# A change to a kernel

A Trainium2 kernel in raw Bass. Each change is traced through the code before it is run; then its result is given, and at the end why.

## The inputs

From the reference program:

~~~python
D_MODEL = 1024
BATCH = 1
SEQ = 256
DEPTH = 2
GMLP_GROUPS = 8
GMLP_GROUP_DIM = 64
GMLP_WIDTH = GMLP_GROUPS * GMLP_GROUP_DIM
CHUNK = 128
MLA_HEADS = 8
QK_NOPE_DIM = 64
QK_ROPE_DIM = 32
V_HEAD_DIM = 64
Q_LORA_RANK = 384
KV_LORA_RANK = 256
QK_HEAD_DIM = QK_NOPE_DIM + QK_ROPE_DIM
MLA_WIDTH = MLA_HEADS * V_HEAD_DIM
ROPE_THETA = 10000.0
Q_BLOCK = 128
IN_SPLITS = (
    GMLP_WIDTH,
    2 * GMLP_WIDTH,
    2 * GMLP_WIDTH + Q_LORA_RANK,
    2 * GMLP_WIDTH + Q_LORA_RANK + KV_LORA_RANK,
    2 * GMLP_WIDTH + Q_LORA_RANK + KV_LORA_RANK + QK_ROPE_DIM,
    2 * GMLP_WIDTH + Q_LORA_RANK + KV_LORA_RANK + QK_ROPE_DIM + D_MODEL,
)
IN_TOTAL = 2 * GMLP_WIDTH + Q_LORA_RANK + KV_LORA_RANK + QK_ROPE_DIM + 2 * D_MODEL
DENSE_FF = 2752
N_EXPERTS = 8
TOP_K = 2
EXPERT_FF = 3584
MOE_BLOCK = 128
N_DENSE = (DEPTH + 1) // 2
N_MOE = DEPTH // 2
EPS = 1e-6
kernel_name = "hybrid_gmlp_mla_moe_block"
_drawn_inputs = setup_inputs
def setup_inputs(seed: int = 0) -> dict:
    key = jax.random.key(seed)
    ks = iter(jax.random.split(key, 32))
    L, D = DEPTH, D_MODEL
    def nrm(shape, scale):
        return jax.random.normal(next(ks), shape, jnp.float32) * scale
    return {
        "x": nrm((BATCH, SEQ, D), 1.0),
        "c": nrm((BATCH, D), 1.0),
        "positions": jnp.broadcast_to(jnp.arange(SEQ, dtype=jnp.int32)[None, :], (BATCH, SEQ)),
        "ada_w": nrm((L, D, 6 * D), D ** -0.5),
        "ada_b": nrm((L, 6 * D), 0.02),
        "norm_mix_pre": 1.0 + nrm((L, D), 0.05),
        "norm_mix_post": 1.0 + nrm((L, D), 0.05),
        "norm_ffn_pre": 1.0 + nrm((L, D), 0.05),
        "norm_ffn_post": 1.0 + nrm((L, D), 0.05),
        "w_in": nrm((L, D, IN_TOTAL), D ** -0.5),
        "gmlp_ln_g": 1.0 + nrm((L, GMLP_WIDTH), 0.05),
        "gmlp_ln_b": nrm((L, GMLP_WIDTH), 0.02),
        "gmlp_ws": nrm((L, GMLP_GROUPS, CHUNK, CHUNK), CHUNK ** -0.5),
        "gmlp_bs": 1.0 + nrm((L, GMLP_GROUPS, CHUNK), 0.02),
        "mla_q_norm": 1.0 + nrm((L, Q_LORA_RANK), 0.05),
        "mla_w_uq": nrm((L, Q_LORA_RANK, MLA_HEADS * QK_HEAD_DIM), Q_LORA_RANK ** -0.5),
        "mla_kv_norm": 1.0 + nrm((L, KV_LORA_RANK), 0.05),
        "mla_w_ukv": nrm((L, KV_LORA_RANK, MLA_HEADS * (QK_NOPE_DIM + V_HEAD_DIM)), KV_LORA_RANK ** -0.5),
        "w_branch_a": nrm((L, GMLP_WIDTH, D), GMLP_WIDTH ** -0.5),
        "w_branch_b": nrm((L, MLA_WIDTH, D), MLA_WIDTH ** -0.5),
        "w_out": nrm((L, D, D), D ** -0.5),
        "ffn_w_gate": nrm((N_DENSE, D, DENSE_FF), D ** -0.5),
        "ffn_w_up": nrm((N_DENSE, D, DENSE_FF), D ** -0.5),
        "ffn_w_down": nrm((N_DENSE, DENSE_FF, D), DENSE_FF ** -0.5),
        "moe_router": nrm((N_MOE, D, N_EXPERTS), D ** -0.5),
        "moe_router_bias": nrm((N_MOE, N_EXPERTS), 0.01),
        "moe_w1": nrm((N_MOE, N_EXPERTS, D, EXPERT_FF), D ** -0.5),
        "moe_w3": nrm((N_MOE, N_EXPERTS, D, EXPERT_FF), D ** -0.5),
        "moe_w2": nrm((N_MOE, N_EXPERTS, EXPERT_FF, D), EXPERT_FF ** -0.5),
    }
def setup_inputs(seed=0):
    import zlib
    import numpy as np
    out = dict(_drawn_inputs(seed))
    spreads = {}
    factors = {'mla_q_norm': 5.888, 'gmlp_ln_b': 2.67}
    for name, (base, spread) in spreads.items():
        noise = np.random.default_rng([zlib.crc32(name.encode()), seed]).standard_normal(out[name].shape)
        drawn = base * np.exp(spread * noise) if base else spread * noise
        out[name] = __import__('jax').numpy.asarray(drawn.astype(out[name].dtype))
    for name, factor in factors.items():
        out[name] = (out[name] * factor).astype(out[name].dtype)
    return out
~~~

## The kernel

This version passes the check below. Parts that the changes do not touch are left out, as marked.

~~~python
import itertools
from contextlib import ExitStack
import numpy as np
import concourse.bass as bass
from concourse import mybir
P = 128
D = 1024
SEQ = 256
T = SEQ // P
K = D // P
L = 2
GROUPS, GDIM = 8, 64
GW = GROUPS * GDIM
HEADS, NOPE, ROPE, VD = 8, 64, 32, 64
QKD = NOPE + ROPE
QR, KVR = 384, 256
# ... lines 17 to 29 left out
EXPERTS = 8
# ... lines 31 to 35 left out
CH = 2048
NRAW, NHIGH = 9, 5
# ... lines 38 to 43 left out
PLACES = ONCE_AT + 2
RETURN = 52
PER_ITEM = 6 * NG
PAIRED = 58
LAST_PAIR = EXPERTS * PER_ITEM - 2
# ... lines 49 to 94 left out
        at = FF_SIZES[:j].count(w)
# ... lines 96 to 113 left out
        for a, (_, _, at) in enumerate(ADA_AT):
# ... lines 115 to 118 left out
STREAM = stream()
RAW_OF = {(kind, n, q): r for r, (kind, n, q) in enumerate(STREAM)}
NR = len(STREAM)
# ... lines 122 to 124 left out
def raw_ring():
    out, free, fills, last = [], [(0, slot) for slot in range(NRAW)], [0] * PLACES, [None] * PLACES
    def fill(slot, r, by):
        out.append((slot, fills[by], last[slot], by))
        last[slot] = r
# ... lines 130 to 141 left out
    at = {slot: n for n, slot in free}
    pairs = [(max(at[a], at[b]), a, b) for a, b in PAIRS]
    for c in range(PAIRED, ITEMS * PER_ITEM, 2):
        pairs = sorted(p for p in pairs if not (p[1] > NRAW and c >= LEAVE or p[2] == NRAW and c >= EXPERTS * PER_ITEM))
        _, a, b = pairs.pop(0)
        pairs.append((NR + c + 1 + HELD, a, b))
        fills[a] += 1
        if c == LAST_PAIR:
            fills[b] += 1
        fill(a, NR + c, a)
        fill(b, NR + c + 1, b if c == LAST_PAIR else a)
    return out
RING = raw_ring()
LAST_IN = [max(r for r, place in enumerate(RING) if place[0] == slot) for slot in range(PLACES)]
def paired(c):
    return c >= PAIRED and c != LAST_PAIR
GATES = [(l, v) for l, v in ADA if v in (G_M, G_F)]
def spot(kind, g, half=1):
    if kind == "w2":
# ... lines 161 to 164 left out
def item_order():
    out = []
    for g in range(NG):
        out += [(spot(kind, g, 0), kind, g) for kind in ("w1", "w3")]
        if g:
            out.append((spot("w2", g - 1, 0), "w2", g - 1))
# ... lines 171 to 176 stand in the diff
UNITS_ALL = EXPERTS * NG
TINY = EXPERTS - 1
TINY_CAP = P // 4
# ... lines 180 to 186 stand in the diff
        small = n in SMALL_AT
        item, g = divmod(at[small], NG)
        out.append(((SMALL_ITEMS if small else LARGE_ITEMS)[item], g))
        at[small] += 1
# ... lines 191 to 195 left out
SMALL = [i in SMALL_ITEMS for i, _ in UNITS]
# ... lines 197 to 199 left out
PREP_OF = {i: p for p, i in enumerate(PREPS)}
# ... lines 201 to 204 left out
FINISHED = {i: f + 1 for f, i in enumerate(FINISH)}
FINISH_AT = {FINAL[i] + 2: i for i in FINISH}
CLEAR_AT = PREP_AT[END][1] + 1
ROWS_OUT = {}
for _n in range(UNITS_ALL):
    if _n in FINISH_AT:
        ROWS_OUT[FINISH_AT[_n]] = 16 * (len(ROWS_OUT) + 1)
    if _n == CLEAR_AT:
        ROWS_OUT[END] = 16 * (len(ROWS_OUT) + 1)
ALL_ROWS = max(ROWS_OUT.values())
# ... lines 215 to 218 left out
def unit_chunk(n, kind, half):
    if kind == "w2":
        n += 1
    return max(6 * n - 2, 0) + {"w1": 0, "w3": 2, "w2": 4 if n < UNITS_ALL else 0}[kind] + half
# ... lines 223 to 234 left out
CQ_BANK, KR_BANK, V_BANK, U_BANK = (0, 5), (1, 6), (2, 3), (4, 7)
# ... lines 236 to 245 left out
def build(nc, A, out):
    with ExitStack() as ctx:
        def sb(name, shape, dt=f32):
            return ctx.enter_context(nc.sbuf_tensor(name, shape, dt))
        def sem(name):
            return ctx.enter_context(nc.semaphore(name))
# ... lines 252 to 261 left out
        r4 = sb("r4", [P, 4 * 512])
        r57 = sb("r57", [P, CH])
        r5, r7 = r57[:, 0:D], r57[:, D:CH]
# ... lines 265 to 277 left out
        AB = sb("scale_shift", [P, 2 * L, 2, K])
        ident = sb("ident", [P, P])
        ones = sb("ones", [P, P])
        before = sb("before", [P, P])
# ... lines 282 to 286 left out
        ms, rstd = sb("mean_sq", [P, 4]), sb("rstd", [P, 4])
# ... lines 288 to 311 left out
        ps = ctx.enter_context(nc.psum_tensor("ps", [P, 8, 512], f32))
        y_sb = r2[:, :].rearrange("p (t d) -> p t d", t=T)
# ... lines 314 to 317 left out
        scratch = r3[:, 0:T * D].rearrange("p (t d) -> p t d", t=T)
# ... lines 319 to 326 left out
        S = r4[:, :].rearrange("p (u s) -> p u s", u=4)
# ... lines 328 to 332 left out
        y_exp = r6[:, 0:T * D].rearrange("p (t d) -> p t d", t=T)
# ... lines 334 to 337 left out
        gate_f = r7
# ... lines 339 to 393 left out
        def raw_of(r, e=CH):
            slot = RING[r][0]
            if slot >= ONCE_AT:
                return (r3, r57)[slot - ONCE_AT][:, 0:e]
            if slot == HIDDEN_AT:
                return b_whole[1].rearrange("p k s -> p (k s)")[:, 0:e]
            if slot >= TURNED_AT:
                return hT_raw[slot - TURNED_AT][:, 0:e]
            if slot >= HIGH_AT:
                return hi_raw[:, slot - HIGH_AT, 0:e]
            return raw[:, row_of(slot), 0:e] if slot <= NRAW else r6[:, (slot - NRAW - 1) * CH:(slot - NRAW - 1) * CH + e]
# ... lines 405 to 409 left out
        def wait_emptied(engine, r):
            if r >= NR:
                engine.wait_ge(used, NW + r - NR + 1)
# ... lines 413 to 422 left out
        def wait_full(engine, r):
            _, fill, _, by = RING[r]
            engine.wait_ge(raw_full[by], 16 * (fill + (NRAW <= by < ONCE_AT)))
# ... lines 426 to 434 left out
        def col(at, n=1):
# ... lines 436 to 442 left out
        raw_full = [sem(f"raw_full{i}") for i in range(NRAW)] + early_in + half_in + second_in[:1] + [sem(f"once_full{i}") for i in range(2)]
# ... lines 444 to 454 left out
        var_ready, rstd_ready = sem("var_ready"), sem("rstd_ready")
        sq_done, diag_ready, xt_full = (sem(n) for n in ("sq_done", "diag_ready", "xt_full"))
# ... lines 457 to 473 left out
        m_gt, m_gtc, m_silu, m_hb, m_t, m_hh, m_h = (sem(n) for n in ("m_gt", "m_gtc", "m_silu", "m_hb", "m_t", "m_hh", "m_h"))
        m_yc, m_sc, m_acc, m_y0 = sem("m_yc"), sem("m_sc"), sem("m_acc"), sem("m_y0")
        first_hot, idx_full, idx_ready = sem("first_hot"), sem("idx_full"), sem("idx_ready")
        xr_full, xr_act, xr_dve = sem("xr_full"), sem("xr_act"), sem("xr_dve")
        bw_ready, bw_full, ov_ready, hot0_ready, x0_act = (sem(n) for n in ("bw_ready", "bw_full", "ov_ready", "hot0_ready", "x0_act"))
# ... lines 479 to 485 stand in the diff
        o_done, out_done = sem("o_done"), sem("out_done")
        v_step, v_loop, v_rows = sem("v_step"), sem("v_loop"), sem("v_rows")
        p_step = sem("p_step")
        block = ctx.enter_context(nc.Block())
        @block.sync
        def _(sp):
            sp.dma_start(c_row, A["c"]).then_inc(c_in, 16)
            for t in range(T):
                sp.dma_start(x[:, t, :], A["x"][0, t * P:(t + 1) * P, :]).then_inc(x_in[t], 16)
            def slot_free(r):
                slot, _, before_, _ = RING[r]
                if before_ is not None:
                    wait_emptied(sp, before_)
                elif slot == NRAW:
                    sp.wait_ge(brT_full, T * L)
                elif slot == NRAW + 1 or slot >= ONCE_AT:
                    sp.wait_ge(o_full, T * L)
                elif slot == NRAW + 2:
                    sp.wait_ge(mt_full, 4 * L)
                elif slot == HIDDEN_AT:
                    sp.wait_ge(used, CHUNK["m1.ab3"] + 1)
                elif slot >= TURNED_AT:
                    sp.wait_ge(used, CHUNK["m1.wo3"] + 1)
                elif slot >= HIGH_AT:
                    sp.wait_ge(used, max(s for s in range(PLAIN, NW) if (s - PLAIN) % NHIGH == slot - HIGH_AT) + 1)
            def early_load(s):
                _, t, (a, b), _ = WEIGHTS[s]
                sp.dma_start(early[s], A[t][a, b]).then_inc(early_in[s], 16)
            def first_pair(kk, arrived):
                for s in range(2):
                    _, t, (a, b), e = WEIGHTS[s]
                    at = slice(kk * e // 2, (kk + 1) * e // 2)
                    sp.dma_start(early[s][:, at], A[t][a, b][:, at]).then_inc(arrived[s], 16)
            for r, (kind, n, q) in enumerate(STREAM):
                slot_free(r)
                if kind == "first" and q < 2:
                    sp.dma_start(raw_of(r)[:, 0:D], A["w_first"][q, :, 0:D]).then_inc(half_in[q], 16)
                    sp.dma_start(raw_of(r)[:, D:CH], A["w_first"][q, :, D:CH]).then_inc(raw_full[q], 16)
                    if q == 0:
                        sp.dma_start(cols[:, :], A["cols"]).then_inc(consts_in, 16)
                    first_pair(q, (early_in, second_in)[q])
                    continue
                if kind == "first":
                    src, e = A["w_first"][q], CH
                elif kind == "ada":
                    l, v = ADA[n]
                    src, e = A["w_ada"][l, v, q], CH
                else:
                    _, t, (a, b), e = WEIGHTS[n]
                    src = A[t][a, b]
                sp.dma_start(raw_of(r, e), src).then_inc(raw_full[RING[r][0]], 16)
                if kind == "first":
                    early_load(q)
            def moe_load(c, kind, e, g):
                src = A["moe_" + kind]
                src = src[e, g] if isinstance(e, int) else src[bass.ds(e, 1), g, :, :].rearrange("e p n -> p (e n)")
                if paired(c):
                    sp.wait_ge(used, NW + max(RING[NR + c + half][2] for half in range(2)) - NR + 1)
                    sp.dma_start(pair_of(NR + c), src).then_inc(raw_full[RING[NR + c][3]], 16)
                    return
# ... lines 546 to 552 stand in the diff
                    i, g = UNITS[n]
                    moe_load(unit_chunk(n, kind, 0), kind, expert[i], g)
            def item_loads(i, e):
                for c, kind, g in item_order() + LAST:
                    moe_load(i * PER_ITEM + c, kind, e, g)
            for n, (i, g) in enumerate(UNITS):
                if g == 0 and i:
                    sp.wait_ge(experts_ready, 1)
                    expert[i] = sp.value_load(info[0:1, i:i + 1], min_val=0, max_val=EXPERTS - 1)
                unit_loads(n, ("w1", "w3"))
                if n:
# ... lines 564 to 570 stand in the diff
            sp.wait_ge(route_ready, 1)
            spare = sp.value_load(info[0:1, ITEMS:ITEMS + 1], min_val=0, max_val=SPARE)
            store(0)
            with sp.If(spare > 0):
                for i in range(EXPERTS, ITEMS):
                    with sp.If(spare > i - EXPERTS):
                        item_loads(i, sp.value_load(info[0:1, i:i + 1], min_val=0, max_val=EXPERTS - 1))
                store(1)
                sp.wait_ge(out_done, 128)
            sp.wait_ge(out_done, 64)
        @block.gpsimd
        def _(pool):
# ... lines 583 to 590 left out
            def take_gate(g, dst, s):
                pool.wait_ge(gate_out, 16 * (g + 1))
                pool.dma_start(dst[:, :], gate_rows[g:g + 1].rearrange("o p k -> o (p k)").to_broadcast([P, D])).then_inc(s, 16)
# ... lines 594 to 598 left out
            pool.memset(ident[:, :], 0.0).then_inc(p_step, 1)
# ... lines 600 to 625 left out
            def link(ins):
                steps[0] += 1
                ins.then_inc(p_step, 1)
                pool.wait_ge(p_step, steps[0])
# ... lines 630 to 704 left out
            def scatter_rows(i):
                f = FINISHED[i]
                pool.wait_ge(m_yc, f)
                small = i in SMALL_ITEMS
                if ROWS_OUT[i] > 16:
                    pool.wait_ge(rows_out, ROWS_OUT[i] - 16)
                parts = P // small_cap(i) if small else 1
                pool.indirect_dma_start(out={1: rows_y, 2: half_rows_y, 4: quarter_rows_y}[parts],
                                        out_offset=bass.IndirectOffsetOnAxis(ap=yidx[:, i:i + 1], axis=0),
                                        in_=y_rows[small][:, 0:D // parts], in_offset=None,
                                        bounds_check=K_TOP * SEQ * parts - 1, oob_is_err=False).then_inc(rows_out, 16)
            def clear_rows(i):
# ... lines 717 to 719 left out
                pool.wait_ge(rows_out, ROWS_OUT[i] - 16)
                pool.indirect_dma_start(out=half_rows_y, out_offset=bass.IndirectOffsetOnAxis(ap=yidx[:, i:i + 1], axis=0),
                                        in_=no_rows, in_offset=None,
                                        bounds_check=2 * K_TOP * SEQ - 1, oob_is_err=False).then_inc(rows_out, 16)
            for n in range(UNITS_ALL):
                if n in FINISH_AT:
                    scatter_rows(FINISH_AT[n])
                if n == CLEAR_AT:
# ... lines 728 to 739 stand in the diff
                for c, dst in enumerate((y_exp[:, t, :], y_second[t][:, :])):
                    at = K_TOP * t + c
                    pool.indirect_dma_start(out=dst, out_offset=None, in_=rows_y[0:K_TOP * SEQ],
                                            in_offset=bass.IndirectOffsetOnAxis(ap=final_row[:, at:at + 1], axis=0),
                                            bounds_check=K_TOP * SEQ - 1, oob_is_err=False).then_inc(y_in, 16)
        @block.scalar
        def _(act):
            done = [PLAIN]
            def hi_part(s):
# ... lines 749 to 753 left out
                act.activation(high_of(s, e), raw_of(r, e), ACT.Copy).then_inc(hi_done, 1)
# ... lines 755 to 760 left out
            def moe_hi(*chunks):
                for c in chunks:
                    if c in SPLIT_NO:
                        r, s = NR + c, split_at(c)
                        wait_full(act, r)
                        act.wait_ge(used, split_used(s - NHIGH))
                        act.activation(high_of(s), raw_of(r), ACT.Copy).then_inc(hi_done, 1)
            def item_hi(i, lo_c, hi_c):
                moe_hi(*range(i * PER_ITEM + lo_c, i * PER_ITEM + hi_c))
            roots, sums = [0], [0]
            def std(acc, at):
                roots[0] += 1
                act.wait_ge(var_ready, roots[0])
                act.wait_ge(sq_done, sums[0])
                act.activation(rstd[:, at:at + 1], acc[:, 1:2], ACT.Sqrt, bias=acc[:, 0:1]).then_inc(rstd_ready, 1)
            def root(n, at=0):
                roots[0] += 1
                act.wait_ge(var_ready, roots[0])
                act.activation(rstd[:, at:at + n], ms[:, at:at + n], ACT.Sqrt).then_inc(rstd_ready, 1)
# ... lines 780 to 783 left out
            def square_half(dst, src, half, acc):
                act.activation(dst, src, ACT.Square, scale=D ** -0.5, accum_out=acc[:, half:half + 1]).then_inc(sq_done, 1)
# ... lines 786 to 803 left out
            def h_high(m, t, b):
                k0 = 2 * b
                if b == 2:
                    act.wait_ge(xt_full, 4 * m + 2 * t + 2)
                    for k in (k0, k0 + 1):
                        a = act.activation(hf[:, k, t * P:(t + 1) * P], ps[:, X_BANK[t] + 1, (k - 4) * P:(k - 3) * P], ACT.Identity,
                                           scale=AB[:, m, 0, k:k + 1], bias=AB[:, m, 1, k:k + 1])
# ... lines 811 to 828 left out
            def h_first(k):
# ... lines 830 to 832 left out
                act.activation(h0[:, k, :], ps[:, X_FIRST[b], (k % 2) * SEQ:(k % 2 + 1) * SEQ], ACT.Identity,
                               scale=AB[:, 0, 0, k:k + 1], bias=AB[:, 0, 1, k:k + 1]).then_inc(hf_ready, 1)
# ... lines 835 to 843 left out
            def mixer(l):
# ... lines 845 to 871 left out
                for kk in range(LATC):
                    act.wait_ge(latT_full, 3 * l + kk // 2 + 1)
                    at = COL_QN + l * QC + kk if kk < QC else COL_KVN + l * KC + kk - QC
                    act.activation(bTh[:, kk, :], ps[:, [5, 6, 0][kk // 2], (kk % 2) * SEQ:(kk % 2 + 1) * SEQ],
                                   ACT.Identity, scale=col(at)).then_inc(latTh_ready, 1)
# ... lines 877 to 903 left out
                def exps(u):
                    heads, keys = (4, P) if u < 2 else (2, SEQ)
                    act.wait_ge(nmx_ready, 6 * l + UNIT_AT[u] + 1)
                    for h in range(heads):
                        m = act.activation(S[:, u % 4, h * keys:(h + 1) * keys], S[:, u % 4, h * keys:(h + 1) * keys],
                                           ACT.Exp, bias=nmx[:, u, h:h + 1], scale=QKD ** -0.5,
                                           accum_out=psum_p[:, u, h:h + 1])
# ... lines 911 to 1005 left out
            act.activation(r4[:, 1024:1024 + T * EXPERTS], r4[:, 1024:1024 + T * EXPERTS], ACT.Exp).then_inc(ex_done, 1)
            def first_scaled(h):
                act.wait_ge(m_gath, h + 1)
                for kk in (2, 3):
                    k = 4 * h + kk
                    m = act.activation(x_small(0)[:, k, :], ps[:, GATHER_BANK[k // 2], (k % 2) * P:(k % 2) * P + HALF_CAP], ACT.Identity,
                                       scale=AB[:, 3, 0, k:k + 1], bias=AB[:, 3, 1, k:k + 1])
                m.then_inc(x0_act, 1)
            def rows_scaled(i, h):
# ... lines 1015 to 1023 left out
                for kk in range(4):
                    k = 4 * h + kk
                    cap = small_cap(i) if small else P
                    m = act.activation(x_small(i)[:, k, 0:cap] if small else x_staged[:, k, :],
                                       ps[:, 3, kk * P:kk * P + cap], ACT.Identity,
                                       scale=AB[:, 3, 0, k:k + 1], bias=AB[:, 3, 1, k:k + 1])
                m.then_inc(m_xf, 1)
            def rows_hi(i, h):
# ... lines 1032 to 1035 left out
                else:
                    act.wait_ge(used, NW + max(LAST_IN[TURNED_AT:HIDDEN_AT]) - NR + 1)
# ... lines 1038 to 1049 left out
            def weighted_y(i):
                small, before_ = i in SMALL_ITEMS, same_kind_before(FINISH, i)
                act.wait_ge(used, NW + unit_chunk(FINAL[i], "w2", 1) + 1)
                if before_ is not None:
                    act.wait_ge(rows_out, ROWS_OUT[before_])
                if small:
                    w = D * small_cap(i) // P
                    act.activation(y_rows[True][:, 0:w], ps[:, 6, 0:w], ACT.Identity, scale=held[:, i, 2:3]).then_inc(m_yc, 1)
                else:
                    act.activation(y_rows[False].rearrange("p (c s) -> p c s", c=2), ps[:, 4:6, :], ACT.Identity,
                                   scale=held[:, i, 2:3]).then_inc(m_yc, 1)
            def up_done(n, kind):
                act.wait_ge(used, NW + unit_chunk(n, kind, 1) + 1)
            def unit(n):
# ... lines 1064 to 1082 left out
                if (i, g) == (END, 3):
                    act.wait_ge(m_gt, 1)
                    act.activation(r4[:, 512:512 + SEQ], ps[:, 3, 0:SEQ], ACT.Copy).then_inc(m_gtc, 1)
# ... lines 1086 to 1101 left out
            def spare_item(i):
# ... lines 1103 to 1109 left out
                for g in range(NG):
# ... lines 1111 to 1116 left out
                    if g == 3:
                        act.wait_ge(m_gt, i - (EXPERTS - 2))
                        act.activation(r4[:, 512:512 + SEQ], ps[:, 7, 0:SEQ], ACT.Copy).then_inc(m_gtc, 1)
# ... lines 1120 to 1123 left out
            def last_y():
                act.wait_ge(rows_out, ROWS_OUT[LARGE_ITEMS[-1]])
                act.wait_ge(used, NW + EXPERTS * PER_ITEM)
                act.activation(r5[:, 0:512], ps[:, 6, :], ACT.Copy).then_inc(m_yc, 1)
            def drain(i):
                act.wait_ge(m_y0, i - (EXPERTS - 1))
                act.activation(r5[:, 0:512], ps[:, 4, :], ACT.Copy).then_inc(m_yc, 1)
                act.wait_ge(used, i * PER_ITEM + (NW + PER_ITEM))
                act.activation(r5[:, 512:1024], ps[:, 5, :], ACT.Copy).then_inc(m_yc, 1)
            def y_half(q):
                act.activation(scratch[:, q // 2, (q % 2) * 512:(q % 2 + 1) * 512], y_exp[:, q // 2, (q % 2) * 512:(q % 2 + 1) * 512],
                               ACT.Square, scale=D ** -0.5, accum_out=ms[:, q:q + 1]).then_inc(sq_done, 1)
            for h in range(2):
                first_scaled(h)
            for n in range(UNITS_ALL):
                unit(n)
# ... lines 1140 to 1147 stand in the diff
            spare = act.value_load(info[0:1, ITEMS:ITEMS + 1], min_val=0, max_val=SPARE)
            with act.If(spare > 0):
                for i in range(EXPERTS, ITEMS):
                    with act.If(spare > i - EXPERTS):
# ... lines 1152 to 1154 left out
                for q in range(4):
                    y_half(q)
# ... lines 1157 to 1159 left out
        def _(dve):
            steps = [0]
            def link(ins):
                steps[0] += 1
                ins.then_inc(v_step, 1)
                dve.wait_ge(v_step, steps[0])
            done = [PLAIN]
            def ada_quarter(a, q):
# ... lines 1168 to 1170 left out
                for kk in range(2):
                    w = raw_of(r)[:, kk * D:(kk + 1) * D]
                    k = 2 * q + kk
                    m = dve.scalar_tensor_tensor(w, w, 1.0, cbc[:, :], ALU.mult, ALU.mult, accum_out=av[:, k:k + 1])
# ... lines 1175 to 1221 left out
            def lo_part(s):
                r, e = RAW_OF["w", s, 0], WEIGHTS[s][3]
                dve.wait_ge(hi_done, s - PLAIN + 1)
                dve.tensor_tensor(low_of(r, e), raw_of(r, e), high_of(s, e).bitcast(f32), ALU.subtract).then_inc(raw_done, 1)
# ... lines 1226 to 1233 left out
            roots = [0]
            def root(n):
                link(dve.tensor_scalar(ms[:, 0:n], ms[:, 0:n], EPS, None, ALU.add))
                dve.reciprocal(ms[:, 0:n], ms[:, 0:n]).then_inc(var_ready, 1)
                roots[0] += 1
                dve.wait_ge(rstd_ready, roots[0])
            def mean_square(src, scratch, at, width):
                return dve.scalar_tensor_tensor(scratch, src, 1.0 / width, src, ALU.mult, ALU.mult, accum_out=ms[:, at:at + 1])
            def moe_lo(*chunks):
                for c in chunks:
                    if c in SPLIT_NO:
                        r, s = NR + c, split_at(c)
                        dve.wait_ge(hi_done, s - PLAIN + 1)
                        dve.tensor_tensor(low_of(r), raw_of(r), high_of(s).bitcast(f32), ALU.subtract).then_inc(raw_done, 1)
            def item_lo(i, lo_c, hi_c):
                moe_lo(*range(i * PER_ITEM + lo_c, i * PER_ITEM + hi_c))
            squares = [0]
            def diagonal(t):
                dve.tensor_scalar(diag[:, t, :], ident[:, :], rstd[:, T + t:T + t + 1], None, ALU.mult).then_inc(diag_ready, 1)
# ... lines 1253 to 1267 left out
            def guard(acc):
                squares[0] += 2
                dve.wait_ge(sq_done, squares[0] - 1)
# ... lines 1271 to 1274 left out
            def mixed(n, t, last, gate):
                if t:
                    dve.wait_ge(used, CHUNK[last] + 1)
# ... lines 1278 to 1290 left out
            def residual(n, t):
                dve.wait_ge(rstd_ready, roots[0])
# ... lines 1293 to 1295 left out
            def turned(t):
                guard(msx[:, t, :])
                dve.wait_ge(rstd_ready, roots[0])
# ... lines 1299 to 1301 left out
                else:
                    for half in range(2):
                        at = slice(half * 512, (half + 1) * 512)
                        dve.tensor_scalar(y_sb[:, t, at], x[:, t, at], rstd[:, T + t:T + t + 1], None, ALU.mult).then_inc(xs_ready, 1)
            def turnover(n, last, gate, arrived, l):
# ... lines 1307 to 1315 left out
                dve.wait_ge(rstd_ready, roots[0])
# ... lines 1317 to 1335 left out
            for t in range(T):
                dve.wait_ge(x_in[t], 16)
                dve.scalar_tensor_tensor(y_sb[:, t, :], x[:, t, :], 1.0 / D, x[:, t, :], ALU.mult, ALU.mult,
                                         accum_out=msx[:, t, 1:2]).then_inc(x_squared, 1)
# ... lines 1340 to 1541 left out
            dve.wait_ge(rstd_ready, roots[0])
# ... lines 1543 to 1550 left out
            dve.wait_ge(rstd_ready, roots[0])
# ... lines 1552 to 1687 left out
            def hidden(n):
                dve.wait_ge(m_silu, n + 1)
                dve.wait_ge(used, NW + unit_chunk(n, "w3", 1) + 1)
# ... lines 1691 to 1697 left out
            def small_hidden(n):
                dve.wait_ge(m_silu, n + 1)
                dve.wait_ge(used, NW + unit_chunk(n, "w3", 1) + 1)
                w = up_width(n)
                dve.tensor_tensor(h_small[:, 0:w], h_small[:, 0:w], ps[:, 1, 0:w], ALU.mult).then_inc(m_sm, 1)
# ... lines 1703 to 1711 left out
            def add_y(i, q, bank=7):
                ya = y_exp[:, q // 2, (q % 2) * 512:(q % 2 + 1) * 512]
                if q == 0 and i >= EXPERTS:
                    dve.wait_ge(m_acc, (i - (EXPERTS - 1)) * 4)
                dve.wait_ge(m_sc, (i - (EXPERTS - 1)) * 4 + q + 1)
                dve.tensor_tensor(ya, ya, ps[:, bank, :], ALU.add).then_inc(m_acc, 1)
            def written_rows():
# ... lines 1719 to 1721 left out
                for t in range(T):
                    for c in range(K_TOP):
                        at = slice(K_TOP * t + c, K_TOP * t + c + 1)
                        link(dve.scalar_tensor_tensor(ex[:, t, :], rank[:, t, :], float(c), lg[:, t, :], ALU.is_equal, ALU.mult,
                                                      accum_out=there[:, at]))
# ... lines 1727 to 1795 left out
            def drain(i):
                for q in range(4):
                    add_y(i, q, DRAIN[q])
                dve.wait_ge(m_acc, (i - (EXPERTS - 1)) * 4 + 4)
                dve.memset(small[:, 0:1], 0.0)
            def y_inverse(t):
                squares[0] += 2
                dve.wait_ge(sq_done, squares[0])
                link(dve.scalar_tensor_tensor(ms[:, 2 * t:2 * t + 1], ms[:, 2 * t:2 * t + 1], EPS, ms[:, 2 * t + 1:2 * t + 2],
                                              ALU.add, ALU.add))
                dve.reciprocal(ms[:, t:t + 1], ms[:, 2 * t:2 * t + 1]).then_inc(var_ready, 1)
                roots[0] += 1
            def gated(t):
                return dve.tensor_tensor(y_sb[:, t, :], y_exp[:, t, :], gate_f[:, :], ALU.mult)
            def last_residual(t):
                for half in range(2):
                    at = slice(half * 512, (half + 1) * 512)
                    dve.scalar_tensor_tensor(o_sb[:, t, at], y_sb[:, t, at], rstd[:, t:t + 1], x[:, t, at],
                                             ALU.mult, ALU.add).then_inc(o_done, 1)
            first_x()
            for n in range(UNITS_ALL):
                unit(n)
            dve.wait_ge(y_in, 16 * T * K_TOP)
            for t in range(T):
# ... lines 1820 to 1839 stand in the diff
                        drain(i)
                dve.memset(small[:, 1:2], 0.0).then_inc(sum_ready, 1)
                gated(0)
                link(gated(1))
# ... lines 1844 to 1851 stand in the diff
                pe.matmul(o, wh, mh, start=first, stop=False)
                pe.matmul(o, wh, ml, start=False, stop=False)
                return pe.matmul(o, wl, mh, start=False, stop=last)
            def chunk(name):
# ... lines 1856 to 1868 left out
            def scaled_turn(m):
                for k in range(K):
                    if k % 4 == 0:
                        pe.wait_ge(xs_ready, 1 + 2 * (m - 1) + k // 4 + 1)
                    a = pe.transpose(ps[:, X_BANK[1] + k // 4, (k % 4) * P:(k % 4 + 1) * P], y_sb[:, 1, k * P:(k + 1) * P], ident[:, :])
# ... lines 1874 to 1893 left out
            def block_products(k):
                pe.wait_ge(hf_ready, k + 1)
                parts = (("ck", QR + KVR + ROPE, ((CQ_BANK, 0, QR), (KR_BANK, QR, KVR + ROPE))), ("v", GW, ((V_BANK, 0, GW),)))
# ... lines 1897 to 2268 left out
            def gather(i, part, bank=7):
                for kk in range(4):
                    k = 4 * part + kk
                    for t in range(T):
                        m = pe.matmul(ps[:, bank, kk * P:(kk + 1) * P], x[:, t, k * P:(k + 1) * P], r4[:, t * P:(t + 1) * P],
                                      start=(t == 0), stop=(t == T - 1))
                m.then_inc(m_gath, 1)
            def slot_rows(i):
# ... lines 2277 to 2284 left out
                for t in range(T):
                    m = pe.matmul(ps[:, 4 if p < 3 else 3, 0:4], r4[:, 512 + t * P:512 + (t + 1) * P], vals[:, t, :], start=(t == 0), stop=(t == T - 1))
                m.then_inc(idx_full, 1)
            def turn_rows(i, h):
# ... lines 2289 to 2292 left out
                for kk in range(4):
                    k = 4 * h + kk
                    for t in range(T):
                        m = pe.matmul(ps[:, 3, kk * P:kk * P + width], x[:, t, k * P:(k + 1) * P], r4[:, t * P:t * P + width],
                                      start=(t == 0), stop=(t == T - 1))
                m.then_inc(m_gath, 1)
            def moe_part(c):
                pe.wait_ge(raw_done, NR + SPLIT_NO[c] + 1)
                return high_of(split_at(c)), low_of(NR + c)
# ... lines 2302 to 2307 stand in the diff
                width = total * cap // P
                for q in range(P // cap):
                    m = pe.matmul(ps[q * cap:(q + 1) * cap, bank, 0:width], stationary,
                                  w[:, at + q * width:at + (q + 1) * width], start=first, stop=last)
                return m
            def small_up(n, kind):
                i, g = UNITS[n]
                for half in range(2):
                    if kind == "w1" and g == 0 and i:
                        pe.wait_ge(m_xf, 2 * PREP_OF[i] + half - 1)
                    w = whole_part(unit_chunk(n, kind, half))
# ... lines 2319 to 2325 left out
            def unit_up(n, kind):
# ... lines 2327 to 2331 left out
                for half in range(2):
                    if kind == "w1" and g == 0:
                        pe.wait_ge(m_x, 2 * (i - 1) + half + 1)
                    wh, wl = moe_part(unit_chunk(n, kind, half))
# ... lines 2336 to 2340 left out
            def unit_turn(n):
                if SMALL[n]:
                    pe.wait_ge(m_sm, N_SMALL[n + 1])
                else:
                    pe.wait_ge(m_hb, N_LARGE[n + 1])
                src = h_small if SMALL[n] else h_large
                for c in range(up_width(n) // P if SMALL[n] else 4):
                    m = pe.transpose(ps[:, 2, c * P:(c + 1) * P], src[:, c * P:(c + 1) * P], ident[:, :])
                m.then_inc(m_t, 1)
            def unit_down(n, turn_next=False):
                i, g = UNITS[n]
                small = SMALL[n]
                if g == 0:
                    before_ = same_kind_before(FINISH + [END], i)
                    if before_ is not None:
                        pe.wait_ge(m_yc, FINISHED[before_])
                    elif not small:
                        pe.wait_ge(idx_ready, 3)
# ... lines 2359 to 2366 stand in the diff
                                       g == 0 and c == 0, g == NG - 1 and c == 3)
                        m.then_inc(used, 1)
                        if turn_next and half == 0:
                            unit_turn(n + 1)
                    return
                for half in range(2):
                    wh, wl = moe_part(unit_chunk(n, "w2", half))
                    for cc, q in itertools.product(range(2), range(2)):
                        c = 2 * half + cc
                        w = slice(cc * D + q * 512, cc * D + (q + 1) * 512)
# ... lines 2377 to 2404 left out
            def spare_item(i):
# ... lines 2406 to 2417 left out
                pe.wait_ge(m_acc, (i - (EXPERTS - 1)) * 4)
# ... lines 2419 to 2436 left out
            def spare_down(i, g, turn_next=False, last=False):
                pe.wait_ge(m_h, i * NG + g + 1)
                for half in range(2):
                    wh, wl = part(i, PER_ITEM - 2 + half if g == NG - 1 else spot("w2", g, half))
                    order = [(cc, q) for cc in range(2) for q in range(2)]
                    if last and half:
                        order = [(cc, q) for q in range(2) for cc in range(2)]
                    for cc, q in order:
                        c = 2 * half + cc
                        k = 4 * (g % 2) + c
                        w = slice(cc * D + q * 512, cc * D + (q + 1) * 512)
                        m = three(ps[:, 4 + q, :], bTh[:, k, 0:P], bTl[:, k, 0:P], wh[:, w], wl[:, w],
                                  g == 0 and c == 0, g == NG - 1 and c == 3)
                        if last and half and (cc, q) == (1, 0):
# ... lines 2451 to 2454 left out
            def scatter(i, q, bank=7):
                if q and bank == 7:
                    pe.wait_ge(m_acc, (i - (EXPERTS - 1)) * 4 + q)
                m = pe.matmul(ps[:, bank, :], r4[:, 512 + (q // 2) * P:512 + (q // 2 + 1) * P], r5[:, (q % 2) * 512:(q % 2 + 1) * 512],
                              start=True, stop=True)
                m.then_inc(m_sc, 1)
            def drain(i):
                spare_down(i, NG - 1, last=True)
                pe.wait_ge(m_gtc, i - (EXPERTS - 2))
                for q in range(4):
                    if q < 2:
                        pe.wait_ge(m_yc, EXPERTS + 2 * (i - EXPERTS) + q + 1)
                    scatter(i, q, DRAIN[q])
            def last_scatter():
                pe.wait_ge(m_gtc, 1)
# ... lines 2470 to 2479 stand in the diff
            spare = pe.value_load(info[0:1, ITEMS:ITEMS + 1], min_val=0, max_val=SPARE)
            with pe.If(spare > 0):
                for i in range(EXPERTS, ITEMS):
                    with pe.If(spare > i - EXPERTS):
                        spare_item(i)
                        drain(i)
OUT_SHAPE = (1, SEQ, D)
# ... lines 2487 to 2498 left out
def lay_out(i):
    w_in = i["w_in"]
    u, v, cq, kr, ga, gb = np.split(w_in, np.cumsum([GW, GW, QR, KVR + ROPE, D]), axis=-1)
# ... lines 2502 to 2553 left out
~~~

## The check

Each version is built for the chip and then run in the instruction-level simulator with its race detector on. The run must end, and the outputs must be finite and agree with the reference within bounds. A version can fail by a data race, a semaphore race, a deadlock, NaN or inf, wrong values, a read of memory that it has not written, or a refusal by the build. The simulator fills memory that was never written with NaN and refuses most reads of bytes that still belong to an earlier tile.

## Change 1, to the kernel above

~~~diff
--- before.py
+++ after.py
@@ -171,6 +171,7 @@
     return out
 LAST = [(PER_ITEM - 2, "w2", NG - 1)]
 DRAIN = (7, 0, 1, 2)
+SUM_BANK = (3, 4, 5, 7)
 LARGE = 5
 HALF_CAP = P // 2
 K_TOP = 2
@@ -180,7 +181,7 @@
 SMALL_ITEMS = (0, 5, TINY, 6)
 LARGE_ITEMS = tuple(range(1, LARGE))
 SMALL_AT = (0, 1, 2, 3, 4, 5, 6, 7, 8, 9, 11, 13, 16, 19,
-            22, 25, 28, 31, 34, 37, 41, 44, 47, 49, 52, 53, 54, 55)
+            22, 25, 28, 31, 34, 37, 41, 45, 50, 51, 52, 53, 54, 55)
 def units():
     out, at = [], [0, 0]
     for n in range(UNITS_ALL):
@@ -479,7 +480,7 @@
         x0_dve = sem("x0_dve")
         ym_done, xh_done, hf_dve, hbt_full, rs_ready = (sem(n) for n in ("ym_done", "xh_done", "hf_dve", "hbt_full", "rs_ready"))
         rows_out, y_in, y_whole = sem("rows_out"), sem("y_in"), sem("y_whole")
-        m_sm = sem("m_sm")
+        m_sm, last_half_in = sem("m_sm"), sem("last_half_in")
         rows_marked, y_cleared = sem("rows_marked"), sem("y_cleared")
         tiny_slots = sem("tiny_slots")
         small_ready, experts_ready, half_ready = sem("small_ready"), sem("experts_ready"), sem("half_ready")
@@ -546,7 +547,11 @@
                 for half in range(2):
                     r = NR + c + half
                     slot_free(r)
-                    sp.dma_start(raw_of(r), src[:, half * CH:(half + 1) * CH]).then_inc(raw_full[RING[r][3]], 16)
+                    parts = 2 if c + half == LAST_PAIR + 1 else 1
+                    for q in range(parts):
+                        at, w = q * CH // parts, CH // parts
+                        landed = last_half_in if parts == 2 and q == 0 else raw_full[RING[r][3]]
+                        sp.dma_start(raw_of(r)[:, at:at + w], src[:, half * CH + at:half * CH + at + w]).then_inc(landed, 16)
             expert = {0: 0}
             def unit_loads(n, kinds):
                 for kind in kinds:
@@ -564,7 +569,7 @@
                     unit_loads(n - 1, ("w2",))
             unit_loads(UNITS_ALL - 1, ("w2",))
             def store(n):
-                for i, (t, half) in enumerate(((1, 0), (1, 1), (0, 0), (0, 1))):
+                for i, (t, half) in enumerate(((0, 0), (0, 1), (1, 0), (1, 1))):
                     sp.wait_ge(o_done, 4 * n + i + 1)
                     at = slice(half * 512, (half + 1) * 512)
                     sp.dma_start(out[0, t * P:(t + 1) * P, at], o_sb[:, t, at]).then_inc(out_done, 16)
@@ -728,12 +733,14 @@
                     clear_rows(END)
                     wait_emptied(pool, LAST_IN[ONCE_AT + 1])
                     take_gate(3, gate_f, gate_f_in)
-            pool.wait_ge(rows_out, ALL_ROWS)
             pool.wait_ge(m_gath, 2 * EXPERTS)
             wait_emptied(pool, LAST_IN[NRAW + 1])
             for t in range(T):
+                if t:
+                    pool.wait_ge(rows_out, ROWS_OUT[TINY])
                 pool.memset(y_second[t][:, :], 0.0).then_inc(y_cleared, 1)
             pool.memset(y_exp, 0.0).then_inc(y_cleared, 1)
+            pool.wait_ge(rows_out, ALL_ROWS)
             pool.wait_ge(rows_marked, 1)
             pool.wait_ge(y_cleared, T + 2)
             for t in range(T):
@@ -1140,8 +1147,9 @@
             act.activation(warm[:, :], warm[:, :], ACT.Sqrt)
             last_y()
             for q in range(4):
-                act.wait_ge(m_acc, q + 1)
-                y_half(q)
+                act.wait_ge(m_sc, q + 1)
+                act.activation(scratch[:, q // 2, (q % 2) * 512:(q % 2 + 1) * 512], ps[:, SUM_BANK[q], :],
+                               ACT.Square, scale=D ** -0.5, accum_out=ms[:, q:q + 1]).then_inc(sq_done, 1)
                 if q % 2:
                     root(1, q // 2)
             act.wait_ge(route_ready, 1)
@@ -1820,20 +1828,23 @@
                 dve.tensor_tensor(y_exp[:, t, :], y_exp[:, t, :], y_second[t][:, :], ALU.add).then_inc(y_whole, 1)
             dve.wait_ge(y_whole, T)
             dve.wait_ge(gate_f_in, 16 * L)
-            for q in range(3):
-                add_y(EXPERTS - 1, q, DRAIN[q])
-            y_inverse(0)
-            add_y(EXPERTS - 1, 3, DRAIN[3])
-            dve.wait_ge(m_acc, 4)
-            gated(1)
-            y_inverse(1)
-            link(gated(0))
-            dve.wait_ge(rstd_ready, roots[0])
-            last_residual(1)
-            last_residual(0)
+            for t in range(T):
+                for half in range(2):
+                    q = 2 * t + half
+                    dve.wait_ge(sq_done, squares[0] + half + 1)
+                    m = dve.tensor_tensor(y_sb[:, t, half * 512:(half + 1) * 512], ps[:, SUM_BANK[q], :], gate_f[:, half * 512:(half + 1) * 512],
+                                          ALU.mult)
+                m.then_inc(y_whole, 1)
+                y_inverse(t)
+            dve.wait_ge(y_whole, 2 * T)
+            for t in range(T):
+                dve.wait_ge(rstd_ready, roots[0] - T + t + 1)
+                last_residual(t)
             spare = dve.value_load(info[0:1, ITEMS:ITEMS + 1], min_val=0, max_val=SPARE)
             with dve.If(spare > 0):
                 dve.wait_ge(out_done, 64)
+                for q in range(4):
+                    dve.tensor_copy(y_exp[:, q // 2, (q % 2) * 512:(q % 2 + 1) * 512], ps[:, SUM_BANK[q], :]).then_inc(m_acc, 1)
                 for i in range(EXPERTS, ITEMS):
                     with dve.If(spare > i - EXPERTS):
                         spare_item(i)
@@ -1844,8 +1855,8 @@
                 y_inverse(0)
                 y_inverse(1)
                 dve.wait_ge(rstd_ready, roots[0])
+                last_residual(0)
                 last_residual(1)
-                last_residual(0)
         @block.tensor
         def _(pe):
             def three(o, wh, wl, mh, ml, first, last):
@@ -2302,6 +2313,9 @@
             def whole_part(c):
                 wait_full(pe, NR + c)
                 return raw_of(NR + c)
+            def half_part(c):
+                pe.wait_ge(last_half_in, 16)
+                return raw_of(NR + c)
             def part(i, c):
                 return moe_part(i * PER_ITEM + c)
             def beside(bank, total, cap, stationary, w, at, first, last):
@@ -2359,8 +2373,11 @@
                 pe.wait_ge(m_h, n + 1)
                 if small:
                     for half in range(2):
-                        w = whole_part(unit_chunk(n, "w2", half))
+                        last = unit_chunk(n, "w2", half) == LAST_PAIR + 1
+                        w = half_part(LAST_PAIR + 1) if last else whole_part(unit_chunk(n, "w2", half))
                         for cc in range(2):
+                            if last and cc:
+                                w = whole_part(LAST_PAIR + 1)
                             cap, turned = small_cap(i), up_width(n) // P
                             c = 2 * half + cc
                             m = beside(6, D, cap, hT_small(n)[:, c % turned, c // turned * cap:(c // turned + 1) * cap], w, cc * D,
@@ -2470,10 +2487,17 @@
                 pe.wait_ge(m_yc, EXPERTS)
                 for q in range(4):
                     at = slice(q % 2 * HALF_CAP, (q % 2 + 1) * HALF_CAP)
-                    pe.matmul(ps[:, DRAIN[q], :], r4[at, 512 + q // 2 * P:512 + (q // 2 + 1) * P], r5[at, 0:512],
-                              start=True, stop=True).then_inc(m_sc, 1)
+                    pe.matmul(ps[:, SUM_BANK[q], :], r4[at, 512 + q // 2 * P:512 + (q // 2 + 1) * P], r5[at, 0:512],
+                              start=False, stop=True).then_inc(m_sc, 1)
+            def first_sums():
+                pe.wait_ge(m_gtc, 1)
+                pe.wait_ge(m_yc, EXPERTS - 1)
+                pe.wait_ge(y_whole, T)
+                for q in range(4):
+                    pe.matmul(ps[:, SUM_BANK[q], :], ident[:, :], y_exp[:, q // 2, q % 2 * 512:(q % 2 + 1) * 512], start=True, stop=False)
             for n in range(UNITS_ALL):
                 unit(n)
+            first_sums()
             unit_down(UNITS_ALL - 1)
             last_scatter()
             pe.wait_ge(route_ready, 1)
~~~

### Trace

1. The hunks in order.
 - `SUM_BANK = (3, 4, 5, 7)` is new.
 - `SMALL_AT` moves its tail to 41, 45, 50..55.
 - Semaphore `last_half_in` is new.
 - `moe_load` splits chunk `LAST_PAIR + 1` into two DMAs.
 - `store` writes t = 0 first.
 - Pool moves its `rows_out` wait for `ALL_ROWS` after the memsets and adds `ROWS_OUT[TINY]` before `y_second[1]`.
 - ACT squares straight from PSUM after `m_sc`.
 - DVE multiplies PSUM by `gate_f`; the spare branch copies PSUM into `y_exp`.
 - PE gains `half_part`, `first_sums`, and `start=False` in `last_scatter`.

2. Schedule. NG = 7, since EXPERT_FF 3584 over 512 is 7, so PER_ITEM is 42 and there are 56 units. The new `SMALL_AT` has 14 entries up to 19, 7 from 22 to 41, then 45 and 50..55, which makes 28 = 4 x 7. Item 0 takes 0..6, item 5 ends at 19, TINY ends at 41, item 6 takes 45, 50..55. The last large item takes 42, 43, 44, 46..49. Its scatter, `FINISH_AT[FINAL[i] + 2]`, falls at 51 and TINY's at 43, both inside Pool's loop. `ROWS_OUT` is built in the loop's own order (finish, then clear), so the thresholds follow. The preparation tables are left out.

3. Split load. LAST_PAIR = 8*42 - 2 = 334, which is `unit_chunk(55, "w2", 0)` = 6*56 - 2. `paired(334)` is false, so the half loop runs. At half 1, chunk 335 gives parts = 2: columns 0:1024 increment `last_half_in`, columns 1024:2048 increment `raw_full[RING[r][3]]`. The source offsets 2048 and 3072 match. For chunk 335 the ring gives `by` = b with its own `fills[b] += 1`, so `raw_full[b]` still rises by exactly 16 and `wait_full` is met.

4. Could PE read the second half early? Unit 55 is small; at half 1, cc 0 takes `half_part`, waiting 16, and `beside` reads `cc * D + q * width`, staying in 0:1024. At cc 1, `w = whole_part(LAST_PAIR + 1)` waits for the other DMA. Each DMA has its own semaphore, so no count mixes; the Trainium skill (DMA) says only the full 16 means landed, and both waits ask for full counts. Closed.

5. Deadlock? PE now runs `first_sums()` before `unit_down(55)`, and it waits `y_whole` >= 2. DVE gives that after `unit(55)` and `y_in` 64. `y_in` needs Pool: `m_gath` 16, `wait_emptied(pool, LAST_IN[NRAW + 1])`, `ALL_ROWS`, `rows_marked`.
 - `m_gath` comes from row gathers for item preparation, before unit 55.
 - `LAST_IN[NRAW + 1]` must not be chunk 334 or 335, whose `used` comes from the blocked `unit_down(55)`. `raw_ring` drops pairs with `p[1] > NRAW` once c >= LEAVE; LEAVE is left out, but `y_exp` has lived in that slot and the printed rule exists to free it before the end.
 - `ALL_ROWS` covers seven scatters and the END clear; the latest printed one follows unit 49.
 - DVE's `unit(55)` needs `m_silu` 56 and the `w3` products of unit 55, neither of which waits for `unit_down(55)`; PE then turns its product, the rows of unit 55. `unit_down(n, turn_next=True)` turns unit n + 1 in the middle of unit n's down, so that turn belongs to unit 54's down, inside the loop.
 - `m_yc` 7 needs `weighted_y` for the seven FINISH items, whose products precede unit 55.
 No cycle appears in the printed lines.

6. Are the four banks free at `first_sums`? Bank 3 was last read by ACT's END turn copy; `pe.wait_ge(m_gtc, 1)` covers it. Banks 4 and 5 were read by `weighted_y` of the last large item; `m_yc >= EXPERTS - 1` covers it. Bank 7 was already the first `DRAIN` bank, and `y_whole` now follows all of DVE's units. Small units use 0, 1, 2 and 6 (`h_small` by bank 1, turn bank 2, `beside(6, ...)`). Thus no engine reads these banks there.

7. Accumulation. Each bank gets `start=True, stop=False` over 512 columns and 128 partitions, then `start=False` over the same area. `unit_down(55)` lies between and writes only bank 6. The Trainium skill (PSUM) states that the clear is per bank and quadrant, so bank 6 cannot disturb 3, 4, 5 or 7, and every bit is set by the identity matmul. The sum is `y_exp` plus the END scatter, the value that `add_y` formed. `ident` is still intact, as unit turns use it. K = 64 row slices at 0 or 64 go to separate banks for neighbouring q.

8. ACT and DVE on one bank. ACT waits `m_sc >= q + 1`, then reads bank SUM_BANK[q]. DVE waits `sq_done >= squares[0] + half + 1`, so it reads bank q after ACT's read of q. While DVE reads bank 3, ACT reads 4 and PE writes 5: always different banks. PE's matmul increments `m_sc` itself, a completion signal. Only one tensor input of DVE's multiply is PSUM and the output is SBUF float32. Legal.

9. Root loop. At t = 0: sq_done +1, multiply, +2, multiply, `y_inverse(0)` raises `squares` by 2 and gives `var_ready`. ACT after q = 1 does `root(1, 0)`, waits that, then squares 2 and 3. At t = 1 DVE waits the next two. `y_inverse(1)` writes `ms[:, 1]`, already consumed by the linked op of `y_inverse(0)`. Then `rstd_ready >= roots[0] - 1` for t = 0 and `roots[0]` for t = 1. No cycle, right columns.

10. `y_whole`: increments 3 and 4 come from the multiplies, which depend on PE's later scatter, so PE's wait for 2 and DVE's wait for 4 cannot be met by wrong ones. The first half has no increment, but VectorE is a strict FIFO by the Trainium skill (PSUM), and a multiply behind it carries the increment, so DVE's wait for 4 covers half 0 too. `scratch` in r3 is written after `last_y` waited for all of `used`.

11. Pool's reordered memsets. `y_exp` follows the slot's release. `y_second[1]` waits for TINY's scatter, the last reader of the small `y_rows` since END is only cleared; scatters are chained by `rows_out` waits, so the threshold is ordered. What `y_second[0]` and `y_second[1]` overlay is left out, so whether the earlier memset meets a pending large scatter cannot be formed. The gathers still wait `ALL_ROWS` and `y_cleared` 4.

12. Spare branch and stores. `tensor_copy` fills `y_exp` with 4 `m_acc` increments, which match `(i - 7) * 4` at i = 8. DVE copies precede its spare work in queue order; PE's lines before its `m_acc` wait are left out. `last_residual` and `store` both go t = 0 first in both branches, so the `o_done` counts 1..4 name the right halves.

13. Weighing. No printed line gives a fault. The riskiest new access is `first_sums` into banks still owned by others ahead of `unit_down(55)`, closed by `m_gtc`, `m_yc >= EXPERTS - 1` and `y_whole >= T`. The residual doubt is the hidden overlay of `y_second` and the value of LEAVE. The forecast is a pass.

Verdict before the run: it passes the check (chance of passing: 77 in 100).

### Result

The version passed the check. It also gave the right result on a Trainium2 chip.

## Why change 1 passed

A near version failed with a data race:

~~~text
RaceCondition: Single-core race (core 0)
READ(mean_sq) without proper synchronization with prior op WRITE(mean_sq) which is DVE instruction #988, but this READ is only synchronized with DVE instructions through #987.
Prior Instruction I-5866 : DVE TensorScalarPtr wait:S[sq_done]>=28 out=[dt.float32@mean_sq_set+2:[[4, 128], [1, 1]]] in=[dt.float32@mean_sq_set+2:[[4, 128], [1, 1]], 0.000001, dt.float32@mean_sq_set+3:[[4, 128], [1, 1]]] op0=AluOpType.add reverse0=False op1=AluOpType.add reverse1=False apply_transpose=False is_tensor_scalar_addr=False is_scalar_tensor_tensor=True is_tensor_tensor_scan=False negate_second_output=False  update:S[v_step]++1
[cut]
~~~

From that version to this one:

~~~diff
--- before.py
+++ after.py
@@ -1835,6 +1835,7 @@
                     m = dve.tensor_tensor(y_sb[:, t, half * 512:(half + 1) * 512], ps[:, SUM_BANK[q], :], gate_f[:, half * 512:(half + 1) * 512],
                                           ALU.mult)
+                m.then_inc(y_whole, 1)
                 y_inverse(t)
-            link(m)
+            dve.wait_ge(y_whole, 2 * T)
             for t in range(T):
                 dve.wait_ge(rstd_ready, roots[0] - T + t + 1)
~~~

The place that could most easily have broken is the DVE tail, where two counters serve neighbouring instructions. For each `t`, the last multiply carries `m.then_inc(y_whole, 1)`, and `y_inverse(t)` then links its sum through `v_step`. After the loop, `dve.wait_ge(y_whole, 2 * T)` orders `y_sb` before `last_residual`. The values 3 and 4 can only come from these multiplies. They follow matmuls of `last_scatter`, hence `first_sums`, so PE's wait for 2 is not disturbed.

The near version called `link(m)` after the loop. `link` adds its increment to an instruction already emitted before `y_inverse(1)`. The multiply's `v_step` increment therefore arrives first and can meet the wait meant for the later sum. The message names that sum: DVE #988 writes column 2 of `mean_sq`, adds 0.000001, waits `sq_done` 28 and updates `v_step`. The READ is covered only through #987. The cut message does not name the reader; it is likely the `reciprocal` right after the sum.

The rule comes from the code of `link`: its target counts calls, so an increment must be attached in emission order. The message confirms it. The Trainium skill warns that a same-engine `[P,1]` result can be read stale without a semaphore. The near version on a chip: not run.

The trace in hindsight. Step 10 decided it: it shows that the `y_whole` increments 3 and 4 come only from the multiplies, and that PE's wait for 2 and DVE's wait for 4 cannot be met by others. Step 9 followed `sq_done`, `var_ready` and the columns of `ms`, but the order of `v_step` was not recounted, which is where the near version broke. Steps 2, 5, 6 and 11 rested partly on left-out lines: `FINAL` and `FINISH`, `LEAVE` and the body of `unit`, the use of bank 0, and the overlay of `y_second`. The simulator pass settles these doubts for the check, and the separate chip run gave the right result.

To carry over. When a completion signal is attached to an instruction emitted earlier, check whether a wait on that same counter was already emitted in between, since the earlier instruction's increment can meet it. A separate semaphore, with its count traced against its other waiters, avoids that mix here.
